# A change to a kernel

A Trainium2 kernel in raw Bass. Each change is traced through the code before it is run; then its result is given, and at the end why.

## The inputs

From the reference program:

~~~python
D_MODEL = 1024
BATCH = 1
SEQ = 256
DEPTH = 2
DEC_BATCH = 1
DEC_SEQ = 64
PAST_LEN = 256
CHUNK = 64
Q_BLOCK = 128
EPS = 1e-6
NEG_INF = -1e30
H_A = 4
DK_A = 32
DV_A = 64
GLA_RANK = 16
GLA_TAU = 16.0
H_D = 4
DK_D = 64
DV_D = 128
H_R = 4
DK_R = 64
DV_R = 64
ROPE_BASE = 10000.0
D_FF = 2816
W_GLA = H_A * DV_A
W_DIFF = H_D * DV_D
W_RET = H_R * DV_R
D_MIX = W_GLA + W_DIFF + W_RET
IN_SPLITS = (GLA_RANK, H_A * DK_A, H_A * DK_A, W_GLA, W_GLA,
             2 * H_D * DK_D, 2 * H_D * DK_D, W_DIFF,
             H_R * DK_R, H_R * DK_R, W_RET, W_RET)
D_IN = 3344
kernel_name = 'hymba_gla_diff_retention_macaron_step'
_drawn_inputs = setup_inputs
def setup_inputs(seed: int = 0) -> dict:
    key = jax.random.key(seed)
    ks = jax.random.split(key, 24)
    f32 = jnp.float32
    def nrm(k, shape, scale):
        return jax.random.normal(k, shape, f32) * scale
    def gain(k, shape):
        return 1.0 + 0.05 * jax.random.normal(k, shape, f32)
    return {
        'x_prompt': nrm(ks[0], (BATCH, SEQ, D_MODEL), 1.0),
        'x_sample': nrm(ks[1], (DEC_BATCH, DEC_SEQ, D_MODEL), 1.0),
        'cache_diff_k': nrm(ks[2], (DEPTH, DEC_BATCH, PAST_LEN, H_D, 2 * DK_D), 1.0),
        'cache_diff_v': nrm(ks[3], (DEPTH, DEC_BATCH, PAST_LEN, H_D, DV_D), 1.0),
        'state_gla': nrm(ks[4], (DEPTH, DEC_BATCH, H_A, DK_A, DV_A), 1.0),
        'state_ret': nrm(ks[5], (DEPTH, DEC_BATCH, H_R, DK_R, DV_R), 1.0),
        'ffn1_norm_pre': gain(ks[6], (DEPTH, D_MODEL)),
        'ffn1_w_up': nrm(ks[7], (DEPTH, D_MODEL, 2 * D_FF), D_MODEL ** -0.5),
        'ffn1_w_down': nrm(ks[8], (DEPTH, D_FF, D_MODEL), D_FF ** -0.5),
        'ffn1_norm_post': gain(ks[9], (DEPTH, D_MODEL)),
        'mix_norm_pre': gain(ks[10], (DEPTH, D_MODEL)),
        'w_in': nrm(ks[11], (DEPTH, D_MODEL, D_IN), D_MODEL ** -0.5),
        'w_gla_a2': nrm(ks[12], (DEPTH, GLA_RANK, H_A * DK_A), GLA_RANK ** -0.5),
        'b_gla_a': nrm(ks[13], (DEPTH, H_A * DK_A), 0.1),
        'gla_norm': gain(ks[14], (DEPTH, H_A, DV_A)),
        'diff_lambda': nrm(ks[15], (DEPTH, 4, DK_D), 0.1),
        'diff_subln': gain(ks[16], (DEPTH, DV_D)),
        'ret_norm': gain(ks[17], (DEPTH, H_R, DV_R)),
        'w_out': nrm(ks[18], (DEPTH, D_MIX, D_MODEL), D_MIX ** -0.5),
        'mix_norm_post': gain(ks[19], (DEPTH, D_MODEL)),
        'ffn2_norm_pre': gain(ks[20], (DEPTH, D_MODEL)),
        'ffn2_w_up': nrm(ks[21], (DEPTH, D_MODEL, 2 * D_FF), D_MODEL ** -0.5),
        'ffn2_w_down': nrm(ks[22], (DEPTH, D_FF, D_MODEL), D_FF ** -0.5),
        'ffn2_norm_post': gain(ks[23], (DEPTH, D_MODEL)),
    }
def setup_inputs(seed=0):
    import zlib
    import numpy as np
    out = dict(_drawn_inputs(seed))
    spreads = {}
    factors = {'diff_lambda': 3.473}
    for name, (base, spread) in spreads.items():
        noise = np.random.default_rng([zlib.crc32(name.encode()), seed]).standard_normal(out[name].shape)
        drawn = base * np.exp(spread * noise) if base else spread * noise
        out[name] = jnp.asarray(drawn.astype(out[name].dtype))
    for name, factor in factors.items():
        out[name] = (out[name] * factor).astype(out[name].dtype)
    return out
~~~

## The kernel

This version passes the check below. Parts that the changes do not touch are left out, as marked.

~~~python
from contextlib import ExitStack
import numpy as np
import concourse.bass as bass
from concourse import mybir
F32 = mybir.dt.float32
F32R = mybir.dt.float32r
U8 = mybir.dt.uint8
ACT = mybir.ActivationFunctionType
ALU = mybir.AluOpType
AX = mybir.AxisListType
P = 128
DEPTH, D, D_FF, D_IN = 2, 1024, 2816, 3344
T_P, T_S, PAST = 256, 64, 256
T = T_P + T_S
# ... lines 15 to 17 left out
EPS = 1e-6
# ... lines 19 to 47 left out
STAT_OF = {"b": 4, "c": 5}
STAT_BANK = {"b": 4, "c": 6}
# ... lines 50 to 53 left out
BIAS_AT = (0, 128, 384)
# ... lines 55 to 57 left out
G_BANK = tuple(v if v < OPENING + 2 else (v - OPENING - 2) % 3 for v in range(N_MIX))
# ... lines 59 to 63 left out
SCHEDULE = (
# ... lines 65 to 82 left out
    + [("att_t", 7), ("att_s", 9), ("att_a", 8), ("stat", "a"), ("root", "a")] + P8[24][:1] + [("att_o", 7), ("tok", 7)] + P8[24][1:]
# ... lines 84 to 86 left out
    + [("lo", 2), ("lo", 3), ("att_t", 10), ("stat", "b"), ("att_o", 10), ("att_t", 11), ("root", "b"), ("out", 0), ("att_o", 11),
       ("squares", "c"), ("spread", 4), ("out", 1), ("stat", "c"), ("lo", 4), ("root", "c"), ("out_low", 1), ("spread", 5), ("lo", 5),
# ... lines 89 to 91 left out
def milestones():
    pe, act, dve, pool = [], [], [], []
    for kind, *arg in SCHEDULE:
# ... lines 95 to 98 left out
        elif kind in ("tok", "ret_kt"):
# ... lines 100 to 123 left out
        elif kind in ("gla_state", "ret_state"):
# ... lines 125 to 128 left out
        elif kind in ("gla_o", "ret_s", "ret_o"):
            pe.append(f"{kind}{n}")
            dve.append(f"{kind}{n}")
        elif kind == "ret_mu":
            pe.append(f"ret_mu{n}")
            dve.append(f"ret_xc{n}")
        elif kind == "ret_dec":
            dve.append("ret_dec")
        elif kind == "att_s":
            pe.append(f"att_s{n}")
            dve.append(f"att_max{n}")
            act.append(f"att_e{n}")
        elif kind == "att_a":
            dve.append(f"att_a{n}")
        elif kind == "att_t":
            pe.append(f"att_t{n}")
            act.append(f"att_t{n}")
        elif kind == "att_o":
            pe.append(f"att_o{n}")
            if n % 3 == 2:
                act.append(f"att_o{n}")
                dve.append(f"att_o{n}")
        elif kind == "squares":
            act.append(f"squares_{n}")
# ... lines 153 to 160 stand in the diff
            pe.append(f"spread{n}")
            dve.append(f"head{n}")
    return {"pe": pe, "act": act, "dve": dve, "pool": pool}
MILESTONES = milestones()
READER = {"tok": ("act", "tok"), "ret_kt": ("act", "ret_kt"), "ketok": ("act", "ketok"), "ret_s": ("dve", "ret_s"),
          "ret_state": ("dve", "ret_state"), "ret_o": ("dve", "ret_o"), "ret_mu": ("dve", "ret_xc"), "stat": ("act", "sqrt_")}
SHARED = [(kind, "" if not arg else arg[0]) for kind, *arg in SCHEDULE
          if kind in READER and (kind, *arg) not in (("stat", "b"), ("stat", "c"))]
def constants():
    parts, at = [], {}
    def add(name, a):
        at[name] = (sum(x.shape[1] for x in parts), a.shape[1])
        parts.append(a.astype(np.float32))
    r = np.arange(P)
    add("ident", np.eye(P))
    add("ones", np.ones((P, 1)))
    add("eps", np.full((P, 1), EPS))
    lam = 0.8 - 0.6 * np.exp(-0.3 * np.arange(DEPTH))
    add("lam", np.tile(np.concatenate([lam, 1.0 - lam])[None, :], (P, 1)))
    add("mean64", np.kron(np.eye(2), np.ones((64, 64))) / 64.0)
    add("head128", np.ones((P, 1)) / 128.0)
    pos = np.concatenate([np.arange(T_P), PAST + np.arange(T_S)]).astype(np.float32)
    inv = np.float32(10000.0) ** (-np.arange(32, dtype=np.float32) / np.float32(32))
    ang = pos[None, :] * inv[r % 32][:, None]
    add("cos", np.cos(ang.astype(np.float32)))
    add("sin", np.sin(ang.astype(np.float32)) * np.where(r % 64 < 32, -1.0, 1.0)[:, None])
# ... lines 187 to 189 left out
    for j in range(2):
        add(f"k_dec{j}", np.exp((last - loc)[None, :] * lg[2 * j + r // 64][:, None]))
    for j in range(2):
        add(f"q_dec{j}", np.exp((np.arange(T_S) + 1.0)[None, :] * lg[2 * j + r // 64][:, None]))
    for h in range(H):
# ... lines 195 to 197 left out
        add(f"dec{h}", np.concatenate([diag, samp, diag, np.exp((dt + 128) * lg[h])], axis=1))
    def bias(qp, kp):
        return np.where(kp[None, :] // 64 <= qp[:, None] // 64, -np.abs(qp[:, None] - kp[None, :]), -1e30)
    b2 = bias(PAST + r % 64, np.concatenate([np.arange(PAST), PAST - 64 + r]))
    b2[:, PAST:PAST + 64] = -1e30
    add("bias", np.concatenate([bias(r, r), bias(128 + r, np.arange(256)), b2], axis=1))
# ... lines 204 to 210 left out
    add("mean", mean.reshape(P, -1))
    add("pick", pick.reshape(P, -1))
# ... lines 213 to 220 left out
def build(nc, ins, outs, table_at):
    ctx = ExitStack()
    with ctx:
# ... lines 224 to 255 left out
            def place(name, shape, dt=F32):
                size = (1 if dt == U8 else 4) * int(np.prod(shape[1:]))
                t = nc.alloc_sbuf_tensor_at(name, shape, dt, offset=here[0])
                here[0] += (size + 31) // 32 * 32
                return t
            return place, here
        place, here = placer(base)
# ... lines 263 to 265 left out
        place, here = placer(region)
# ... lines 267 to 271 left out
        place, here = placer(region)
# ... lines 273 to 276 left out
        place, here = placer(region)
# ... lines 278 to 284 left out
        rk_tok = place("rk_tok", [P, 3, 256])
        dk_tok = place("dk_tok", [P, 3, H, P])
        dv_tok = place("dv_tok", [P, 3, H, P])
        gv_tok = place("gv_tok", [P, 3, 256])
        gk_tok = place("gk_tok", [P, 3, P])
        scores = place("scores", [P, H, 4, P])
        probs = place("probs", [P, 2, 4 * P])
        near = probs[:, :, :].rearrange("p s c -> p (s c)")[:, 0:H * 3 * 64].rearrange("p (h c) -> p h c", h=H)
        probs_t = place("probs_t", [P, 3, P])
        kc_t = place("kc_t", [P, H, PAST])
        vc = place("vc", [P, 2, H * P])
        decay = place("decay", [P, T])
        wgt_0 = place("wgt_0", [P, T])
        qk_0 = place("qk_0", [P, 2, T])
        alr = ssum_x
        wgt = [wgt_0, ssum]
        qk_w = [qk_0, sq_2[:, :].rearrange("p (a t) -> p a t", a=2)]
        s0_a = place("s0_a", [P, 2, P])
        s0_r = place("s0_r", [P, 2, P])
        qz0 = here[0]
        qz = place("qz", [P, 2, 2 * T])
        q_s = place("q_s", [P, T_S])
        q_r = place("q_r", [P, 2, T_S])
        st_a = place("st_a", [P, 2, DV_A])
# ... lines 309 to 314 stand in the diff
        assert here[0] <= nc.sbuf_usable_end, (here[0], nc.sbuf_usable_end)
        kc_raw = scores[:, :, :, :].rearrange("p h b c -> p (h b c)")[:, 0:2 * H * P].rearrange("p (i c) -> p i c", i=2)
        ps = ctx.enter_context(nc.psum_tensor("ps", [P, 8, 512], F32))
        ps_g, ps_m = ps[:, 0:4, :], ps[:, 4:8, :]
        ps_stat, ps_rs = ps[:, 6, :], ps[:, 7, :]
        x_out = const[:, table_at["cos"][0]:table_at["cos"][0] + 3 * D].rearrange("p (i c) -> p i c", i=3)
        def half(i, hf):
            return i, slice(hf * 512, hf * 512 + 512)
        def slot(l, u):
            return (l * UNITS + u) % SLOTS
        def C(name):
            a, n = table_at[name]
            return const[:, a:a + n]
        x_chunk = [sem(f"columns_of_x_loaded{c}") for c in range(KD // 2)]
        ident_loaded, first_consts = sem("identity_loaded"), sem("first_constants_loaded")
        gain_loaded, pads_set = sem("first_gains_loaded"), sem("warm_rows_and_empty_rows_set")
        raw_first = [sem(f"raw_first_half{j}") for j in range(KD // 2)]
        first_hi, first_lo = sem("first_halves_high"), sem("first_halves_low")
        par_loaded, lam_loaded = sem("parameters_loaded"), sem("lambda_and_a2_loaded")
        tables_loaded = sem("tables_loaded")
        pick_loaded = sem("pick_loaded")
        zeroed = sem("a2_and_pick_zeroed")
        states_in = sem("states_in")
        masks_loaded = sem("masks_loaded")
# ... lines 339 to 371 left out
        def mark(who, instruction, name):
            reached[who] = reached[who] % len(MILESTONES[who]) + 1
            assert place_of[who][name] == reached[who], (who, name, MILESTONES[who][reached[who] - 1])
            instruction.then_inc(mix[who], 1)
        def after(e, l, who, name):
            e.wait_ge(mix[who], l * len(MILESTONES[who]) + place_of[who][name])
# ... lines 378 to 384 left out
        def _(sp):
            def load(l, u, s, src, k):
                sp.wait_ge(w_used, l * UNITS + u + 1)
                sp.dma_start(raw[s][:, 0:k * P].rearrange("p (k c) -> p k c", k=k), src).then_inc(raw_in[s], 16)
# ... lines 389 to 483 left out
        def _(pool):
            def add_y(l, m):
                for k in range(1, KD):
                    pool.wait_ge(y_norm, (l * 3 + m) * KD + k + 1)
                    pool.tensor_tensor(x[:, k, :], x[:, k, :], y[:, k, :], ALU.add).then_inc(x_new, 1)
            def first_sum_x():
                for k in range(1, KD - 2):
# ... lines 491 to 493 left out
                    i = pool.tensor_tensor(ssum_x[:, :], y[:, 0, :] if k == 1 else ssum_x[:, :], y[:, k, :], ALU.add)
                    i.then_inc(x_add if k < KD - 3 else x_sum_hi, 1)
            def sum_x(l, n):
                for k in range(5, KD):
# ... lines 498 to 500 left out
                    i = pool.tensor_tensor(ssum_x[:, :], y[:, 4, :] if k == 5 else ssum_x[:, :], y[:, k, :], ALU.add)
# ... lines 502 to 521 left out
            for l in range(DEPTH):
# ... lines 523 to 528 left out
                        pool.wait_ge(w_used, SLOTS + 8 + 5 * i)
                        a, b = FIRST + i * (NCONST - FIRST) // PIECES, FIRST + (i + 1) * (NCONST - FIRST) // PIECES
                        pool.dma_start(const[:, a:b], ins["tables"][:, a:b]).then_inc(tables_loaded, 16)
                    pool.wait_ge(zeroed, 2)
                    for g in range(0, P, 32):
                        rows = slice(g, g + HEAD_ROWS)
                        pool.dma_start(pick[rows, :, :].rearrange("p a b -> p (a b)"), ins["tables"][rows, NCONST:]).then_inc(pick_loaded, 16)
                    pool.wait_ge(w_used, SLOTS + 8 + 5 * PIECES)
                    pool.dma_start(mask[:, :], ins["masks"]).then_inc(masks_loaded, 16)
                pool.wait_ge(w_used, SLOTS + l * UNITS + U_MIX)
                then_pass(pool)
                pool.dma_start(kc_raw, ins["cache_diff_k"][bass.ds(l, 1), 0].rearrange("a (i p) h d -> p (a i) (h d)", p=P)
                               ).then_inc(past_in, 16)
                pool.dma_start(vc[:, :, :], ins["cache_diff_v"][bass.ds(l, 1), 0].rearrange("a (i p) h d -> p (a i) (h d)", p=P)
                               ).then_inc(past_in, 16)
                add_y(l, 0)
                sum_x(l, 1)
                pool.memset(s0_a[:, :, :], 0.0)
                pool.memset(s0_r[:, :, :], 0.0).then_inc(zeroed, 1)
                pool.wait_ge(zeroed, 3 + l)
                for h in range(H):
                    pool.dma_start(s0_a[32 * h:32 * h + 32, h // 2, 64 * (h % 2):64 * (h % 2) + 64], ins["state_gla"][l, 0, h]
                                   ).then_inc(states_in, 16)
                for hh in range(2):
# ... lines 553 to 558 stand in the diff
                for kind, *arg in SCHEDULE:
                    n = arg[0] if arg else None
                    if kind == "past" and n == 1:
                        after(pool, l, "pe", "kct1")
                        then_pass(pool)
                        for b, t in ((0, 0), (1, 64), (2, 0)):
                            i = pool.memset(scores[:, :, b, t:t + 64], 0.0)
                        i.then_inc(mem_set, 1)
                    elif kind == "weight":
                        qk(l, n)
                        if n < 6:
                            dist(l, n + 2)
                    elif kind == "gla_state":
                        after(pool, l, "dve", "gla_state")
                        then_pass(pool)
                        for i, name in enumerate(("prompt", "sample")):
                            pool.dma_start(outs[f"state_gla_{name}"][bass.ds(l, 1), 0].rearrange("a h d v -> (a h d) v"),
                                           st_a[:, i, :]).then_inc(st_stored, 16)
                    elif kind == "tok" and n == 7:
                        after(pool, l, "act", "tok7")
                        then_pass(pool)
                        for t, name in ((dk_tok, "k"), (dv_tok, "v")):
                            o = outs[f"new_{name}_prompt"]
                            pool.dma_start(o[bass.ds(l, 1), 0].rearrange("a (i p) h d -> p (a i) (h d)", p=P),
                                           t[:, 0:2, :, :].rearrange("p i h d -> p i (h d)")).then_inc(kv_stored, 16)
# ... lines 584 to 589 stand in the diff
                        for i, name in enumerate(("prompt", "sample")):
                            pool.dma_start(outs[f"state_ret_{name}"][bass.ds(l, 1), 0].rearrange("a (j h) d v -> (a h d) j v", j=2),
                                           st_r[:, i, :, :]).then_inc(st_stored, 16)
                add_y(l, 1)
                sum_x(l, 2)
                if l < DEPTH - 1:
                    add_y(l, 2)
            for hf in range(2):
                r, c = half(2, hf)
                pool.wait_ge(y_scaled, hf + 1)
                pool.tensor_tensor(x_out[:, r, c], x_out[:, r, c], x_in[:, r, c], ALU.add).then_inc(y_last, 1)
            pool.wait_ge(kv_stored, DEPTH * 4 * 16)
            pool.wait_ge(st_stored, DEPTH * 4 * 16)
        @block.tensor
        def _(pe):
            pe.sem_inc(w_used, SLOTS)
            def product(out, s, blk, xh, xl, first, last):
                w = slice(blk * P, blk * P + P)
                pe.matmul(out, w_h[s][:, w], xl, start=first, stop=False)
                pe.matmul(out, w_l[s][:, w], xh, start=False, stop=False)
                return pe.matmul(out, w_h[s][:, w], xh, start=False, stop=last)
            def low_rank_part(s, bank, k0, k1):
                for k in range(k0, k1):
# ... lines 613 to 656 left out
            def stat_x(l, m):
                pe.wait_ge(x_sum, l * 3 + m + 1)
                pe.matmul(ps_stat[:, 0:T], C("ones").broadcast_to([P, P]), ssum[:, :], start=True, stop=True).then_inc(x_stat, 1)
            def stat_y(l, m):
                pe.wait_ge(y_acc, (l * 3 + m + 1) * (KD - 1) + 2)
                for i in range(3):
                    pe.matmul(ps_stat[:, i:i + 1], ssum[:, TOK[i]:TOK[i] + P], C("ones")[:, 0:1], start=i == 0, stop=False,
                              skip_group_check=True)
                pe.wait_ge(y_sq, (l * 3 + m + 1) * KD)
                for i in range(3):
                    mm = pe.matmul(ps_stat[:, i:i + 1], sq[1][:, TOK[i]:TOK[i] + P], C("ones")[:, 0:1], start=False, stop=True,
                                   skip_group_check=True)
                mm.then_inc(ss_mm, 1)
            def spread(l, m):
                pe.matmul(ps_rs[:, 0:256], C("ident"), const[:, 0:256], start=True, stop=True)
                pe.wait_ge(inv_out, l * 3 + m + 1)
                for i in range(3):
                    mm = pe.matmul(ps_rs[:, TOK[i]:TOK[i] + P], inv[:, i:i + 1].broadcast_to([P, P]), C("ident"),
                                   start=True, stop=True)
                mm.then_inc(rs_mm, 1)
            def keep_busy(n):
                for _ in range(n):
                    pe.matmul(ps_stat[:, 128:384], C("ident"), const[:, 0:256], start=True, stop=True, skip_group_check=True)
# ... lines 680 to 722 left out
            def turned(t, banks, k0, k1, done):
                for k in range(k0, k1):
                    for i in range(3):
                        mm = pe.transpose(ps[:, banks[2 * i + k // 4], (k % 4) * P:(k % 4) * P + P], t[:, k, TOK[i]:TOK[i] + P],
                                          C("ident"))
                    if k % 4 == 3:
                        mm.then_inc(done, 1)
            def turn_x(k):
# ... lines 731 to 734 left out
                for i in (2, 0, 1):
                    mm = pe.transpose(ps[:, X_IN_BANK[k % 3], TOK[i]:TOK[i] + P], x_in[:, i, k * P:(k + 1) * P], C("ident"))
# ... lines 737 to 754 left out
            def first_opening():
# ... lines 756 to 762 left out
                pe.transpose(ps_m[:, 2, 0:2 * KD], par_in[0:2 * KD, :], C("ident")[0:2 * KD, 0:2 * KD]).then_inc(par_mm, 1)
# ... lines 764 to 771 left out
                for t in range(OPENING, OPENING + 2):
# ... lines 773 to 782 left out
                    if t == OPENING:
# ... lines 784 to 786 left out
                        pe.transpose(ps_m[:, 3, 0:ROWS], par_in[0:ROWS, :], C("ident")[0:ROWS, 0:ROWS]).then_inc(par_mm, 1)
# ... lines 788 to 807 left out
            def mixer_step(l, kind, n):
                bank3 = ps[:, 3, :]
                if kind == "past":
                    pe.wait_ge(past_in, (l + 1) * 32)
                    pe.wait_ge(evac, l * GROUPS + G_MIX + OPENING + n + 1)
                    for h in range(H):
                        mm = pe.transpose(ps_m[:, n, h * P:(h + 1) * P], kc_raw[:, n, h * P:(h + 1) * P], C("ident"))
# ... lines 815 to 820 left out
                elif kind == "tok":
                    pe.wait_ge(evac, l * GROUPS + G_MIX + SPLITS[n] + 2)
                    shared_free(l, kind, n)
                    for i in range(3):
                        mm = pe.transpose(bank3[:, i * P:(i + 1) * P], z[:, PLACE[SPLITS[n]], TOK[i]:TOK[i] + P], C("ident"))
# ... lines 826 to 850 left out
                elif kind == "ketok":
                    after(pe, l, "dve", "k_end")
                    shared_free(l, kind)
                    for i in range(3):
                        mm = pe.transpose(bank3[:, i * P:(i + 1) * P], qk_w[0][:, 1, TOK[i]:TOK[i] + P], C("ident"))
# ... lines 856 to 878 left out
                elif kind == "ret_kt":
                    after(pe, l, "dve", "ret_dec")
                    shared_free(l, kind, n)
                    for i in range(3):
                        mm = pe.transpose(bank3[:, i * P:(i + 1) * P], y[:, 4 + n, TOK[i]:TOK[i] + P], C("ident"))
                    mark("pe", mm, f"ret_kt{n}")
                elif kind == "ret_state":
# ... lines 886 to 888 left out
                    for j in range(2):
                        c = slice(j * P, (j + 1) * P)
                        for i in range(2):
                            pe.matmul(bank3[:, 2 * j * P:(2 * j + 1) * P], rk_tok[:, i, c], rv_tok[:, i, c], start=i == 0, stop=i == 1,
                                      skip_group_check=True)
                        mm = pe.matmul(bank3[:, (2 * j + 1) * P:(2 * j + 2) * P], rk_tok[:, 2, c], rv_tok[:, 2, c],
# ... lines 895 to 900 left out
                elif kind == "ret_mu":
                    after(pe, l, "dve", f"ret_o{n}")
                    shared_free(l, kind, n)
                    mark("pe", pe.matmul(bank3[:, 0:T], C("mean64"), y[:, 6 + n, :], start=True, stop=True), f"ret_mu{n}")
# ... lines 905 to 918 left out
                elif kind == "att_t":
                    after(pe, l, "dve", f"att_a{n}")
                    after(pe, l, *(("act", f"att_t{n - 1}") if n else ("dve", "gla_o1")))
                    for kt in range(KEYS[ATT[n][1]]):
                        p = probs[:, n % 2, kt * P:(kt + 1) * P]
                        mm = pe.transpose(ps[:, 6, kt * P:(kt + 1) * P], p, C("ident"))
# ... lines 925 to 930 left out
                        after(pe, l, "dve", f"att_o{n - 1}" if h else "ret_s1")
                    for kt in range(KEYS[b]):
                        v = vc[:, kt, h * P:(h + 1) * P] if b == 2 and kt < 2 else dv_tok[:, kt, h, :]
                        mm = pe.matmul(ps[:, 7, b * P:(b + 1) * P], v, probs_t[:, kt, :], start=b == 0, stop=kt == b, skip_group_check=True)
                    mark("pe", mm, f"att_o{n}")
                elif kind == "stat":
                    after(pe, l, "act", f"squares_{n}")
                    if n == "a":
                        shared_free(l, kind, n)
                    elif n == "b":
                        after(pe, l, "dve", "head2")
                    else:
                        after(pe, l, "act", "att_t11")
                    if n == "a":
                        for pair in SQUARE_PAIRS:
                            for q in pair:
                                half, j = ROW_AT[q][0], list(ROW_AT).index(q)
                                mm = pe.matmul(bank3[half:half + 64, 0:T], C("mean")[:, 64 * j:64 * j + 64], z[:, q, :],
                                               start=pair == SQUARE_PAIRS[0], stop=pair == SQUARE_PAIRS[-1], skip_group_check=True)
                    else:
                        for i in range(3):
                            mm = pe.matmul(ps[:, STAT_BANK[n], T + i:T + i + 1], z[:, STAT_OF[n], TOK[i]:TOK[i] + P], C("head128"), start=True, stop=True,
                                           skip_group_check=True)
# ... lines 954 to 960 stand in the diff
                        mm = pe.matmul(ps[:, bank, 0:T], pick[:, n, :], inv_2[:, :], start=True, stop=True)
                    else:
                        for i in range(3):
                            mm = pe.matmul(ps[:, bank, TOK[i]:TOK[i] + P], inv_h[:, n - 4, i:i + 1].broadcast_to([P, P]), C("ident"),
                                           start=True, stop=True)
                    mark("pe", mm, f"spread{n}")
                elif kind == "out":
                    if n == 0:
                        pe.wait_ge(evac, l * GROUPS + G_MIX + N_MIX)
                        after(pe, l, "act", "tok7")
                    opening_step(l, U_OUT, 2, n, HEAD_ORDER, xw_h, xw_l, ("high",) if n == 1 else ("high", "low"))
                elif kind == "out_low":
                    opening_step(l, U_OUT, 2, n, HEAD_ORDER, xw_h, xw_l, ("low",))
            for l in range(DEPTH):
                ffn(l, U_F1, G_F1, 0, 0, 0)
                opening(l, U_MIX, 1, 1)
                pe.wait_ge(tables_loaded, PIECES * 16)
                pe.wait_ge(pick_loaded, 64)
                for kind, *arg in SCHEDULE:
                    if kind == "part":
                        v, k0, k1 = arg
                        if k0 == 0:
                            pe.wait_ge(w_lo, l * UNITS + U_MIX + v + 1)
# ... lines 984 to 998 left out
        def _(act):
# ... lines 1000 to 1004 left out
            act.preload_act_table(ACT.Sqrt)
            def tile(t, k):
                return t[:, k, :] if isinstance(k, int) else t[:, bass.ds(k, 1), :].rearrange("p a t -> p (a t)")
            def split_hi(l, n, k, src, gain):
                scale = 1.0 if gain is None else gains[l][:, gain, k:k + 1]
                dst = xw_h if gain is None else xn_h
                act.activation(dst[:, k, :], src[:, k, :], ACT.Copy, scale=scale).then_inc(xn_hi, 1)
            def root_x(l, m):
                act.wait_ge(x_stat, l * 3 + m + 1)
                act.activation(sq[0][:, :], ps_stat[:, 0:T], ACT.Sqrt, scale=1.0 / D).then_inc(x_root, 1)
            def root_y(l, m, half):
                act.wait_ge(ss_mm, l * 3 + m + 1)
                act.activation(var[:, 0:3], ps_stat[:, 0:3], ACT.Sqrt, scale=(4.0 if half else 1.0) / D).then_inc(ss_sqrt, 1)
# ... lines 1018 to 1021 left out
            def pre(l, n, norm, m, u0):
# ... lines 1023 to 1038 left out
                act.preload_act_table(ACT.Sqrt)
# ... lines 1040 to 1050 left out
            def ffn(l, u0, norm, n):
                f, phase = norm // 4, norm // 2
                pre(l, n, norm, phase, u0)
                act.preload_act_table(ACT.Silu)
                def up_step(i, q, ahead, late):
# ... lines 1056 to 1059 left out
                    act.activation(gate[q][:, :], gate[q][:, :], ACT.Silu).then_inc(silu, 1)
# ... lines 1061 to 1070 left out
                for v in range(KF - 4, KF):
# ... lines 1072 to 1074 left out
                    act.activation(gate[s][:, :], gate[s][:, :], ACT.Silu).then_inc(silu, 1)
# ... lines 1076 to 1100 left out
                act.preload_act_table(ACT.Sqrt)
                y_tile(l, m + 1, None, phase, 3, 1, norm + 1, SLOTS + l * UNITS + d0 + 3 * m + 6)
                root_y(l, phase, True)
            def mixer_step(l, kind, n):
                bank3 = ps[:, 3, :]
                rows3 = bank3[:, 0:3 * P].rearrange("p (i c) -> p i c", i=3)
# ... lines 1107 to 1110 left out
                elif kind == "tok":
                    dst = dk_tok[:, :, n, :] if n < 4 else dv_tok[:, :, n - 4, :] if n < 8 else \
                        (gv_tok if n < 10 else rv_tok)[:, :, n % 2 * P:(n % 2 + 1) * P]
                    after(act, l, "pe", f"tok{n}")
                    mark("act", act.activation(dst, rows3, ACT.Copy), f"tok{n}")
                elif kind == "logit":
                    after(act, l, "pe", "logit")
                    mark("act", act.activation(wgt[0][:, :], ps[:, 7, 0:T], ACT.Abs, bias=smalls[l][:, C_BIAS:C_BIAS + 1]), "abs")
                    act.drain()
                    act.activation(wgt[0][:, :], wgt[0][:, :], ACT.Exp, scale=-1.0)
                    act.drain()
                    mark("act", act.activation(wgt[0][:, :], wgt[0][:, :], ACT.Ln, bias=1.0), "softplus")
                    hi(act, l, U_MIX + 8)
                    act.preload_act_table(ACT.Exp)
                elif kind == "weight":
                    c = LEVELS[n]
                    w = wgt[n % 2][:, 0:T_P if c >= 64 else T].rearrange("p (b c) -> p b c", c=2 * c)
                    if n < 2:
                        if n == 0:
# ... lines 1130 to 1133 left out
                            act.drain()
                        for b in range(T_P // (2 * c)):
                            ref = 1 if n == 0 else 2 * b
                            for side, scale in ((0, -1.0 / 16), (1, 1.0 / 16)):
                                at = slice((2 * b + side) * c, (2 * b + side + 1) * c)
                                i = act.activation(wgt[n][:, at], decay[:, at], ACT.Exp, scale=scale,
                                                   bias=tiny[:, 20 + 3 * side + ref:21 + 3 * side + ref])
# ... lines 1141 to 1152 left out
                elif kind == "gla_keys":
# ... lines 1154 to 1157 left out
                    act.drain()
                    after(act, l, "pool", "qk6")
                    act.activation(wgt[0][:, 0:T_P], decay[:, 0:T_P], ACT.Exp, scale=-1.0 / 16, bias=tiny[:, 0:1])
                    mark("act", act.activation(wgt[0][:, T_P:T], decay[:, T_P:T], ACT.Exp, scale=-1.0 / 16, bias=tiny[:, 1:2]), "to_end")
# ... lines 1162 to 1169 left out
                elif kind == "att_s":
# ... lines 1171 to 1173 left out
                    for m in range(2 if b < 2 else 1):
                        p = probs[:, s, m * keys:(m + 1) * keys]
                        i = act.activation(p, p, ACT.Exp, bias=tiny[:, 8 + 2 * s + m:9 + 2 * s + m],
                                           accum_out=tiny[:, 12 + 2 * s + m:13 + 2 * s + m])
                    mark("act", i, f"att_e{n}")
                elif kind == "att_t":
                    keys = KEYS[ATT[n][1]]
                    after(act, l, "pe", f"att_t{n}")
                    if n:
                        after(act, l, "pe", f"att_o{n - 1}")
                    mark("act", act.activation(probs_t[:, 0:keys, :], ps[:, 6, 0:keys * P].rearrange("p (k c) -> p k c", c=P),
                                               ACT.Copy), f"att_t{n}")
                elif kind == "att_o":
                    if n % 3 == 2:
                        after(act, l, "pe", f"att_o{n}")
                        mark("act", act.activation(y[:, 2 + n // 3, :], ps[:, 7, 0:T], ACT.Copy), f"att_o{n}")
                elif kind == "squares":
                    act.drain()
                    after(act, l, "dve", {"a": "att_o5", "b": "att_o8", "c": "att_o11"}[n])
                    if n == "a":
                        after(act, l, "dve", "ret_xc1")
                        act.activation(z[:, 0:2, :], y[:, 0:2, :], ACT.Square)
                        act.activation(z[:, 6:8, :], y[:, 6:8, :], ACT.Square)
                        i = act.activation(z[:, 2:4, :], y[:, 2:4, :], ACT.Square)
                    else:
# ... lines 1199 to 1209 stand in the diff
                    mark("act", act.activation(pair, pair, ACT.Silu), f"gates{n}")
                elif kind == "spread":
                    after(act, l, "dve", f"head{n}")
                    split_hi(l, 2, n, y, None)
                elif kind == "ahead":
                    for v in (4, 5):
                        hi(act, l, U_OUT + v)
            for l in range(DEPTH):
                ffn(l, U_F1, 0, 0)
                if l == 0:
                    act.wait_ge(lam_s, 1)
                    act.activation(lam_e[:, :], lam_e[:, :], ACT.Exp).then_inc(lam_s, 1)
                pre(l, 1, 2, 1, U_MIX)
                act.preload_act_table(ACT.Exp)
                for v in (6, 7):
                    hi(act, l, U_MIX + v)
                for kind, *arg in SCHEDULE:
                    if kind == "part":
                        if arg[2] == KD and arg[0] + 5 < N_MIX + OPENING:
                            hi(act, l, U_MIX + arg[0] + 5)
                    else:
                        mixer_step(l, kind, arg[0] if arg else None)
                for v in range(N_OUT):
# ... lines 1233 to 1237 left out
                    if v == 0:
                        act.preload_act_table(ACT.Sqrt)
                    for u in AHEAD_OUT.get(v, ()):
# ... lines 1241 to 1255 left out
        def _(dve):
# ... lines 1257 to 1266 left out
            def other_params():
# ... lines 1268 to 1275 left out
                dve.drain()
            def lambda_sums():
# ... lines 1278 to 1281 left out
                for l in range(DEPTH):
                    dve.tensor_scalar(smalls[l][:, C_ATT1:C_ATT1 + 1], smalls[l][:, C_ATT:C_ATT + 1],
                                      C("lam")[:, DEPTH + l:DEPTH + l + 1], None, ALU.mult)
                dve.drain()
                dve.tensor_reduce(lam_e[:, :], lam_p[:, :, :], axis=AX.X, op=ALU.add).then_inc(lam_s, 1)
            def lambda_final():
# ... lines 1288 to 1291 left out
                dve.drain()
                for l in range(DEPTH):
                    dve.tensor_tensor(smalls[l][:, C_LAM:C_LAM + 1], smalls[l][:, C_LAM:C_LAM + 1], C("lam")[:, l:l + 1], ALU.add)
                dve.drain()
# ... lines 1296 to 1298 left out
                dve.drain()
            def tile(t, k):
                return t[:, k, :] if isinstance(k, int) else t[:, bass.ds(k, 1), :].rearrange("p a t -> p (a t)")
            def split_lo(l, n, k, src, gain, at):
                dve.wait_ge(xn_hi, l * 32 + (8 * n + at + 1))
                if gain is None:
                    i = dve.tensor_tensor(xw_l[:, k, :], src[:, k, :], xw_h[:, k, :], ALU.subtract)
                else:
                    i = dve.scalar_tensor_tensor(xn_l[:, k, :], src[:, k, :], gains[l][:, gain, k:k + 1], xn_h[:, k, :],
                                                 ALU.mult, ALU.subtract)
                i.then_inc(xn_lo, 1)
            def inverse_y(l, m):
                dve.wait_ge(ss_sqrt, l * 3 + m + 1)
                dve.reciprocal(inv[:, 0:3], var[:, 0:3]).then_inc(inv_out, 1)
# ... lines 1313 to 1317 left out
            def post(l, n, norm, copied=None):
                add_first(0)
                dve.drain()
                dve.tensor_tensor(x[:, 0, :], x[:, 0, :], y[:, 0, :], ALU.add).then_inc(x_new, 1)
# ... lines 1322 to 1329 left out
            def sum_x(l, m):
                dve.wait_ge(sq_x, (l * 3 + m) * KD + 4)
                dve.scalar_tensor_tensor(ssum[:, :], y[:, 0, :], D * EPS / P, y[:, 1, :], ALU.add, ALU.add)
                dve.drain()
                dve.tensor_tensor(ssum[:, :], ssum[:, :], y[:, 2, :], ALU.add)
                dve.drain()
                dve.tensor_tensor(ssum[:, :], ssum[:, :], y[:, 3, :], ALU.add)
                dve.drain()
                dve.wait_ge(x_sum_hi, l * 3 + m + 1)
                dve.tensor_tensor(ssum[:, :], ssum[:, :], ssum_x[:, :], ALU.add).then_inc(x_sum, 1)
            def root_x(l, m):
                dve.wait_ge(x_root, l * 3 + m + 1)
                dve.reciprocal(rs[:, :], sq[0][:, :])
                dve.drain()
            def first_begin():
# ... lines 1345 to 1354 left out
                dve.scalar_tensor_tensor(ssum[:, :], y[:, KD - 2, :], D * EPS / P, y[:, KD - 1, :], ALU.add, ALU.add)
                dve.drain()
                dve.wait_ge(x_sum_hi, 1)
                dve.tensor_tensor(ssum[:, :], ssum[:, :], ssum_x[:, :], ALU.add).then_inc(x_sum, 1)
# ... lines 1359 to 1366 left out
            def add_square(l, m, phase, b):
                dve.drain()
                dve.wait_ge(y_sq, l * 3 * KD + (m + (phase * KD + 1)))
                dve.tensor_tensor(ssum[:, :], ssum[:, :], sq[b][:, :], ALU.add).then_inc(y_acc, 1)
            def ffn(l, u0, g0, norm):
                f, phase = norm // 4, norm // 2
                def up_step(i, q, ahead, late):
# ... lines 1374 to 1379 left out
                    dve.drain()
# ... lines 1381 to 1395 left out
                for v in range(KF - 4, KF):
# ... lines 1397 to 1401 left out
                    dve.drain()
# ... lines 1403 to 1407 left out
                dve.memset(ssum[:, :], D * EPS / P)
# ... lines 1409 to 1426 left out
            def rows_out(l, m):
                dve.wait_ge(ss_sqrt, l * 3 + m + 1)
                dve.reciprocal(inv[:, 0:3], var[:, 0:3]).then_inc(inv_out, 1)
                dve.drain()
                dve.wait_ge(x_turned, 6)
                for hf in range(2):
                    dve.wait_ge(y_turn, hf + 1)
                    for i in range(2):
                        r, c = half(i, hf)
                        dve.scalar_tensor_tensor(x_out[:, r, c], ps[:, Y_BANK[2 * i + hf], :], inv[:, i:i + 1], x_out[:, r, c],
                                                 ALU.mult, ALU.add).then_inc(y_rows, 1)
            def mixer_step(l, kind, n):
                bank3 = ps[:, 3, :]
                if kind == "logit":
                    after(dve, l, "act", "abs")
                    mark("dve", dve.tensor_scalar(qk_w[0][:, 0, :], ps[:, 7, 0:T], smalls[l][:, C_BIAS:C_BIAS + 1], 0.0, ALU.add, ALU.min),
                         "minus")
                elif kind == "decay":
                    dve.drain()
                    after(dve, l, "act", "softplus")
                    dve.tensor_tensor(qk_w[0][:, 1, :], qk_w[0][:, 0, :], wgt[0][:, :], ALU.subtract)
                    dve.drain()
                    one = C("ones").broadcast_to([P, T_P])
                    la = qk_w[0][:, 1, :]
                    dve.tensor_tensor_scan(decay[:, 0:T_P], one[:, 0:T_P], la[:, 0:T_P], 0.0, ALU.mult, ALU.add)
                    mark("dve", dve.tensor_tensor_scan(decay[:, T_P:T], one[:, 0:T_S], la[:, T_P:T], 0.0, ALU.mult, ALU.add),
                         "decay")
                elif kind == "level":
# ... lines 1455 to 1459 left out
                    elif n == 1:
                        dve.drain()
# ... lines 1462 to 1465 left out
                    else:
                        dve.drain()
# ... lines 1468 to 1484 left out
                elif kind == "gla_state":
                    after(dve, l, "pe", "gla_state")
                    dve.wait_ge(states_in, (l + 1) * 96)
                    for h in range(H):
                        r, c = slice(32 * h, 32 * h + 32), slice(64 * h, 64 * h + 64)
                        dve.tensor_copy(st_a[r, 0, :], ps[r, 4, c])
                        i = dve.scalar_tensor_tensor(st_a[r, 1, :], s0_a[r, h // 2, 64 * (h % 2):64 * (h % 2) + 64], tiny[r, 3:4], ps[r, 4, 256 + 64 * h:320 + 64 * h],
                                                     ALU.mult, ALU.add)
# ... lines 1493 to 1496 left out
                elif kind == "att_s":
# ... lines 1498 to 1502 left out
                    bias = C("bias")[:, BIAS_AT[b]:BIAS_AT[b] + keys].rearrange("p (o c) -> p o c", o=1).broadcast_to([P, maps, keys])
# ... lines 1504 to 1506 left out
                    dve.scalar_tensor_tensor(pr, bias, 2.0 ** (-8.0 * (h + 1) / H),
                                             ps[:, 4:4 + maps, 0:keys], ALU.mult, ALU.add)
                    dve.drain()
                    mark("dve", dve.tensor_reduce(tiny[:, 8 + 2 * s:8 + 2 * s + maps], pr, axis=AX.X, op=ALU.max, negate=True),
                         f"att_max{n}")
                elif kind == "att_a":
# ... lines 1513 to 1518 left out
                    dve.reciprocal(inv_p[:, 0:maps], tiny[:, 12 + 2 * s:12 + 2 * s + maps])
                    dve.drain()
                    if b < 2:
                        p1 = probs[:, s, keys:2 * keys]
                        dve.tensor_scalar(p1, p1, inv_p[:, 1:2], smalls[l][:, C_LAM:C_LAM + 1], ALU.mult, ALU.mult)
                        dve.drain()
# ... lines 1525 to 1528 left out
                elif kind == "att_o":
                    if n % 3 == 2:
                        after(dve, l, "act", f"att_o{n}")
                        v = y[:, 2 + n // 3, T_P:T]
                        mark("dve", dve.tensor_tensor(v, v, ps[:, 7, T:T + T_S], ALU.add), f"att_o{n}")
                elif kind == "rot":
                    zt, t = z[:, RQ + n, :], y[:, n, :]
                    dve.wait_ge(turned_halves[n // 2], (l + 1) * 64)
                    dve.tensor_tensor(t, t, C("sin"), ALU.mult)
                    dve.tensor_tensor(zt, zt, C("cos"), ALU.mult)
                    dve.drain()
                    mark("dve", dve.tensor_tensor(zt, zt, t, ALU.add), f"rot{n}")
                elif kind == "ret_dec":
                    dve.drain()
                    for j in range(2):
                        dve.tensor_tensor(q_r[:, j, :], z[:, RQ + j, T_P:T], C(f"q_dec{j}"), ALU.mult)
                    for j in range(2):
                        i = dve.tensor_tensor(y[:, 4 + j, :], z[:, RK + j, :], C(f"k_dec{j}"), ALU.mult)
                    mark("dve", i, "ret_dec")
                elif kind == "ret_s":
                    after(dve, l, "pe", f"ret_s{n}")
                    for hh, bank in ((0, 3), (1, 7)):
                        i = dve.tensor_tensor(scores_r[:, 2 * n + hh, :, :].rearrange("p b c -> p (b c)"), ps[:, bank, :],
                                              C(f"dec{2 * n + hh}"), ALU.mult)
                    mark("dve", i, f"ret_s{n}")
                elif kind == "ret_state":
                    after(dve, l, "pe", "ret_state")
                    for j in range(2):
                        for hh in range(2):
                            r = slice(64 * hh, 64 * hh + 64)
                            g = float((1.0 - 2.0 ** (-5.0 - (2 * j + hh))) ** T_S)
                            at = 2 * j * P + 64 * hh
                            dve.tensor_copy(st_r[r, 0, j, :], bank3[r, at:at + 64])
                            i = dve.scalar_tensor_tensor(st_r[r, 1, j, :], s0_r[r, j, 64 * hh:64 * hh + 64], g, bank3[r, at + P:at + P + 64],
                                                         ALU.mult, ALU.add)
                    mark("dve", i, "ret_state")
                elif kind == "ret_o":
                    after(dve, l, "pe", f"ret_o{n}")
                    mark("dve", dve.tensor_copy(y[:, 6 + n, :], bank3[:, 0:T]), f"ret_o{n}")
                elif kind == "ret_mu":
                    dve.drain()
# ... lines 1570 to 1586 stand in the diff
                    if n == 5:
                        after(dve, l, "act", "att_o11")
                    i = dve.scalar_tensor_tensor(y[:, n, :], y[:, n, :], smalls[l][:, gains_at[n]:gains_at[n] + 1],
                                                 ps[:, 4 + HEAD_ORDER.index(n) % 2, 0:T], ALU.mult, ALU.mult)
                    if n in (0, 1, 6, 7):
                        dve.drain()
                        after(dve, l, "act", f"gates{n // 6}")
                        i = dve.tensor_tensor(y[:, n, :], y[:, n, :], z[:, PLACE[GR + n if n < 2 else RG + n - 6], :], ALU.mult)
                    mark("dve", i, f"head{n}")
                elif kind == "lo":
                    split_lo(l, 2, n, y, None, HEAD_ORDER.index(n))
                elif kind == "ahead":
                    for v in (4, 5):
                        lo(dve, l, U_OUT + v)
            for l in range(DEPTH):
                if l == 0:
                    first_begin()
                else:
                    begin(l, 0, 0, 0, U_F1)
                ffn(l, U_F1, G_F1, 0)
                begin(l, 1, 2, 1, U_MIX)
                if l == 0:
                    dve.wait_ge(masks_loaded, 16)
                    then_pass(dve)
                    dve.wait_ge(tables_loaded, PIECES * 16)
                def z_tile(v):
                    src = ps[:, G_BANK[v], 0:T]
                    scale = DK_A ** -0.5 if v - 1 == GQ else 0.125 if v - 1 in DQ + (RK, RK + 1) else None
                    dve.wait_ge(w_used, SLOTS + l * UNITS + U_MIX + v + 1)
                    if v == 0:
                        dve.tensor_tensor(alr[:, :], src, rs[:, :], ALU.mult).then_inc(evac, 1)
                    elif v - 1 in DQ:
                        b = DQ.index(v - 1) % 2
                        dve.scalar_tensor_tensor(qz[0:64, b, 0:T], src[0:64, :], scale, rs[0:64, :], ALU.mult, ALU.mult)
                        dve.scalar_tensor_tensor(qz[64:128, b, T:T + T_S], src[64:128, T_P:T], scale, rs[64:128, T_P:T],
                                                 ALU.mult, ALU.mult)
                        dve.scalar_tensor_tensor(qz[64:128, b, T + T_S:2 * T], src[64:128, 0:T_P], scale, rs[64:128, 0:T_P],
                                                 ALU.mult, ALU.mult).then_inc(evac, 1)
                    elif scale is None:
                        dve.tensor_tensor(z[:, PLACE[v - 1], :], src, rs[:, :], ALU.mult).then_inc(evac, 1)
                    else:
                        dve.scalar_tensor_tensor(z[:, PLACE[v - 1], :], src, scale, rs[:, :], ALU.mult, ALU.mult).then_inc(evac, 1)
# ... lines 1629 to 1642 left out
                dve.memset(ssum[:, :], D * EPS / P)
                for v in range(N_OUT):
                    if v < KD - 1:
                        add_square(l, v, 1, v % 2)
                    for u in AHEAD_OUT.get(v, ()):
# ... lines 1648 to 1683 left out
~~~

## The check

Each version is built for the chip and then run in the instruction-level simulator with its race detector on. The run must end, and the outputs must be finite and agree with the reference within bounds. A version can fail by a data race, a semaphore race, a deadlock, NaN or inf, wrong values, a read of memory that it has not written, or a refusal by the build. The simulator fills memory that was never written with NaN and refuses most reads of bytes that still belong to an earlier tile.

## Change 1, to the kernel above

~~~diff
--- before.py
+++ after.py
@@ -153,8 +153,12 @@
         elif kind == "stat":
             pe.append(f"ms_{n}")
         elif kind == "root":
-            act.append(f"sqrt_{n}")
-            dve.append(f"inv_{n}")
+            if n == "a":
+                act.append("sqrt_a")
+                dve.append("inv_a")
+            else:
+                dve.append(f"var_{n}")
+                pool.append(f"inv_{n}")
         elif kind == "gates":
             act.append(f"gates{n}")
         elif kind == "spread":
@@ -309,6 +313,7 @@
         st_r = place("st_r", [P, 2, 2, DV_R])
         tiny = place("tiny", [P, 32])
         var_h = place("var_h", [P, 2, 3])
+        minus_half = place("minus_half", [P, 3])
         inv_h = place("inv_h", [P, 2, 3])
         root_a, inv_a = qz[:, 0, 0:T], qz[:, 0, T:2 * T]
         inv_2 = nc.alloc_sbuf_tensor_at("inv_2", [P, T], F32R, offset=qz0)
@@ -553,6 +558,7 @@
                     pool.dma_start(s0_r[64 * hh:64 * hh + 64, :, 64 * hh:64 * hh + 64],
                                    ins["state_ret"][l, 0].rearrange("(j h) d v -> h d j v", j=2)[hh]).then_inc(states_in, 16)
                 pool.memset(qz[:, :, :], 0.0)
+                pool.memset(minus_half[:, :], -0.5)
                 pool.memset(gk_tok[:, 2, :], 0.0)
                 pool.memset(rk_tok[:, 2, :], 0.0)
                 pool.memset(near[:, :, :], 0.0)
@@ -584,6 +590,10 @@
                             o = outs[f"new_{name}_sample"]
                             pool.dma_start(o[bass.ds(l, 1), 0].rearrange("a p h d -> p (a h d)"),
                                            t[64:128, 2, :, :].rearrange("p h d -> p (h d)")).then_inc(kv_stored, 16)
+                    elif kind == "root" and n != "a":
+                        after(pool, l, "dve", f"var_{n}")
+                        mark("pool", pool.tensor_tensor(inv_h[:, STAT_OF[n] - 4, :], var_h[:, STAT_OF[n] - 4, :], minus_half[:, :], ALU.pow),
+                             f"inv_{n}")
                     elif kind == "ret_state":
                         after(pool, l, "dve", "ret_state")
                         then_pass(pool)
@@ -954,7 +964,7 @@
                     mark("pe", mm, f"ms_{n}")
                 elif kind == "spread":
                     j = HEAD_ORDER.index(n)
-                    after(pe, l, "dve", {4: "inv_b", 5: "inv_c"}.get(n, "inv_a"))
+                    after(pe, l, *{4: ("pool", "inv_b"), 5: ("pool", "inv_c")}.get(n, ("dve", "inv_a")))
                     after(pe, l, "dve", f"head{HEAD_ORDER[j - 2]}" if j >= 2 else "att_max11")
                     bank = 4 + j % 2
                     if n in ROW_AT:
@@ -1199,11 +1209,9 @@
                         i = act.activation(z[:, STAT_OF[n], :], y[:, STAT_OF[n], :], ACT.Square)
                     mark("act", i, f"squares_{n}")
                 elif kind == "root":
-                    dst, src = (root_a, bank3[:, 0:T]) if n == "a" else (var_h[:, STAT_OF[n] - 4, :], ps[:, STAT_BANK[n], T:T + 3])
-                    after(act, l, "pe", f"ms_{n}")
-                    mark("act", act.activation(dst, src, ACT.Sqrt, bias=C("eps")), f"sqrt_{n}")
-                    if n == "c":
-                        act.preload_act_table(ACT.Silu)
+                    if n == "a":
+                        after(act, l, "pe", "ms_a")
+                        mark("act", act.activation(root_a, bank3[:, 0:T], ACT.Sqrt, bias=C("eps")), "sqrt_a")
                 elif kind == "gates":
                     pair = z[:, PLACE[RG if n else GR]:PLACE[RG if n else GR] + 2, :]
                     act.wait_ge(evac, l * GROUPS + G_MIX + N_MIX)
@@ -1570,17 +1578,18 @@
                     after(dve, l, "pe", f"ret_mu{n}")
                     mark("dve", dve.tensor_tensor(y[:, 6 + n, :], y[:, 6 + n, :], bank3[:, 0:T], ALU.subtract), f"ret_xc{n}")
                 elif kind == "root":
-                    after(dve, l, "act", f"sqrt_{n}")
                     if n == "a":
+                        after(dve, l, "act", "sqrt_a")
                         dve.reciprocal(inv_a, root_a)
                         dve.drain()
                         dve.tensor_copy(inv_2[:, :], inv_a)
                         dve.drain()
                         for r in (slice(32, 64), slice(96, P)):
                             i = dve.tensor_tensor(inv_2[r, :], inv_a[r, :], inv_2[r, :], ALU.subtract)
+                        mark("dve", i, "inv_a")
                     else:
-                        i = dve.reciprocal(inv_h[:, STAT_OF[n] - 4, :], var_h[:, STAT_OF[n] - 4, :])
-                    mark("dve", i, f"inv_{n}")
+                        after(dve, l, "pe", f"ms_{n}")
+                        mark("dve", dve.tensor_scalar(var_h[:, STAT_OF[n] - 4, :], ps[:, STAT_BANK[n], T:T + 3], EPS, None, ALU.add), f"var_{n}")
                 elif kind == "spread":
                     gains_at = (C_GLA, C_GLA + 1, C_ATT1, C_ATT1, C_ATT1, C_ATT1, C_RET, C_RET + 1)
                     after(dve, l, "pe", f"spread{n}")
~~~

### Trace

1. Hunks in order.
- `milestones()`: root "a" keeps `sqrt_a` (act) and `inv_a` (dve); "b"/"c" become `var_n` (dve) and `inv_n` (pool).
- Placement: new `minus_half`, [P, 3] fp32, 12 bytes padded to 32, between `var_h` and `inv_h`; `inv_h` moves up 32 bytes.
- Pool: a memset of `minus_half` to -0.5 in each layer.
- Pool schedule loop: new branch for root "b"/"c", a `tensor_tensor` with `ALU.pow` into `inv_h`.
- PE `spread`: waits on pool for heads 4 and 5, on dve `inv_a` otherwise.
- ACT root: only "a" remains; the sqrt of b/c and the Silu preload go.
- DVE root: "a" gets its own mark; b/c add EPS from PSUM banks 4 and 6, columns 320..322, into `var_h`.

2. Milestone counting. `mark` asserts that the name is next in that engine's list. Each engine walks `SCHEDULE` in order, and the lists are built from the same walk. DVE marks `inv_a` at root a, `var_b` at root b, `var_c` at root c, matching the list. ACT marks `sqrt_a` only, as listed. Pool formerly marked the `qk` steps; `inv_b` and `inv_c` are appended at the root entries and marked at the same entries. `after` computes `l * len(MILESTONES[who]) + place_of`, so the longer pool list and shorter act list rescale by themselves. Does a wait still name `sqrt_b` or dve `inv_b`? `SHARED` excludes `("stat", "b")` and `("stat", "c")`, so its `"sqrt_"` prefix only makes `sqrt_a`. The spread wait is changed to pool. No printed line uses an old name; lines 339 to 371 are left out.

3. New branch in the pool chain: `elif kind == "root" and n != "a"`. It stands after the tok 7 branch and before ret_state. For "b", `STAT_OF["b"] - 4` is 0; for "c" it is 1; both index the size-2 dim of `var_h` and `inv_h`. All three operands are [P, 3] fp32 in SBUF.

4. Legality. GpSimd may not touch PSUM: the PSUM read is on DVE, and pool takes `var_h` and `minus_half`, both SBUF. DVE's `tensor_scalar(..., EPS, None, ALU.add)` has the argument shape of the `C_ATT1` line, with an immediate, one PSUM input of 4-byte dtype and an SBUF output. Is `ALU.pow` accepted as a tensor-tensor op on Pool? The Trainium skill does not say; no printed line forbids it. This stays a residual risk, not a finding.

5. Who writes `minus_half` before its first read? `pool.memset(minus_half[:, :], -0.5)` runs in layer l before `for kind, *arg in SCHEDULE`, over all 128 partitions and 3 columns. The read is by the same engine at root b. Could core k start the pow before its memset share ended? Per the Trainium skill's GPSIMD page, core k serves partitions 16k..16k+15 of every instruction and takes N+1 after its share of N; the hazard named there is reading partitions of a different core. Here both cover the same partitions. A semaphore path also lies between: the later scores memset does `i.then_inc(mem_set, 1)`, and the pool `qk6` milestone is waited on by ACT in `gla_keys`, long before attention reaches `var_b`, on which the pow waits. Ordered.

6. Could the memset clobber a live overlaid buffer? It sits directly after the `qz` memset, behind `pool.wait_ge(w_used, SLOTS + l * UNITS + U_MIX)`, `then_pass(pool)` and `add_y(l, 0)`. Its neighbours `var_h` and `inv_h` already occupy that tail. The 32-byte growth faces the assert on `nc.sbuf_usable_end`; the total cannot be formed from the printed lines.

7. Chain for b. PE `stat b` waits for `squares_b` and dve `head2`, writes bank 4 columns 320..322 and marks `ms_b`. DVE waits for `ms_b`, writes `var_h[:, 0, :]`, marks `var_b`. Pool waits for `var_b`, writes `inv_h[:, 0, :]`, marks `inv_b`. PE `spread 4` waits for pool `inv_b`. Each hop is an instruction-attached increment.

8. Bank 4 conflict: can PE write bank 4 while DVE reads it at `var_b`? The printed schedule gives PE att_o 10 (bank 7), att_t 11 (bank 6), out 0 (bank left out) and att_o 11 before spread 4. Spread 4 stands behind `inv_b`, hence behind `var_b`. Out 0's place relative to the read is what it was for the ACT sqrt.

9. Bank 6 for c: `stat c` waits for act `att_t11`, so the last ACT read of bank 6 is over before PE writes. DVE then reads at `var_c`. Next writers, such as `stat_y` and the next layer's `att_t0`, follow spread 5 on PE, which waits for `inv_c`, hence for `var_c`. No DVE read overlaps an ACT read of either bank.

10. Removed ACT waits: ACT no longer waits for `ms_b` and `ms_c`. What did they protect? PE reads `z[:, 4]` and `z[:, 5]` there. Later printed ACT writes are `split_hi` into `xw_h`, which waits for dve `head{n}`, and `gates`, which rewrites the GR and RG rows. `squares` overwrites rows 0..7, and the heads read those rows later; so they are likely not rows 4 or 5. For head 4 the chain ms_b, var_b, inv_b, spread4, head4 still precedes. Closed, save for the left-out `PLACE`.

11. Silu preload: it set the table before `gates`. Without it the load falls at the first Silu; the skill's ScalarE page says the compiler back end puts a load before every activation that needs one, so values do not change.

12. Deadlock: DVE root b waits for `ms_b`, which needs `squares_b` and `head2`, both earlier. Formerly DVE waited for ACT, which waited for the same `ms_b`. Pool at root b waits only for `var_b`; its tok 7 entry stands earlier and waits for act `tok7`, which does not depend on pool's root. PE spread 4 and 5 follow root b and root c in the schedule. The ret_state store depends on dve only. No cycle.

13. Second layer: `var_h` is rewritten at l = 1 after layer 0's pow, via `inv_b`, spread4, head4 on DVE. `inv_h` is rewritten by pool after waiting for layer 1's `var_b`, itself behind layer 1's PE `ms_b`, whose in-order queue comes after layer 0's spread. `minus_half` is rewritten at l = 1 behind Pool's `y_norm` waits in `add_y(l, 1)`, which come after PE's spread 5 and so after its wait for `inv_c`.

14. Values: `head128` gives the mean square; formerly 1/sqrt(mean + EPS), now (mean + EPS)^-0.5. The base is at least about 1e-6, so no NaN arises.

15. Weighing: no fault was found. The riskiest new access is pool's read of `var_h`, closed by `after(pool, l, "dve", f"var_{n}")`, with the PE side closed by the new `("pool", "inv_b")` wait. What remains is the builder's view of pow on Pool and the left-out lines. The forecast is a pass.

Verdict before the run: it passes the check (chance of passing: 83 in 100).

### Result

The version passed the check.

## Why change 1 passed

A near version produced NaN or inf:

~~~text
NonfiniteError: inv_h_97 has 16384 nan elements, 100%
~~~

From that version to this one:

~~~diff
--- before.py
+++ after.py
@@ -158,4 +158,5 @@
                 dve.append("inv_a")
             else:
+                dve.append(f"var_{n}")
                 pool.append(f"inv_{n}")
         elif kind == "gates":
@@ -591,9 +592,7 @@
                                            t[64:128, 2, :, :].rearrange("p h d -> p (h d)")).then_inc(kv_stored, 16)
                     elif kind == "root" and n != "a":
-                        after(pool, l, "pe", f"ms_{n}")
-                        v = var_h[:, STAT_OF[n] - 4, :]
-                        pool.tensor_scalar(v, minus_half[:, :], EPS, None, ALU.add)
-                        pool.drain()
-                        mark("pool", pool.tensor_tensor(inv_h[:, STAT_OF[n] - 4, :], v, minus_half[:, :], ALU.pow), f"inv_{n}")
+                        after(pool, l, "dve", f"var_{n}")
+                        mark("pool", pool.tensor_tensor(inv_h[:, STAT_OF[n] - 4, :], var_h[:, STAT_OF[n] - 4, :], minus_half[:, :], ALU.pow),
+                             f"inv_{n}")
                     elif kind == "ret_state":
                         after(pool, l, "dve", "ret_state")
@@ -1589,4 +1588,7 @@
                             i = dve.tensor_tensor(inv_2[r, :], inv_a[r, :], inv_2[r, :], ALU.subtract)
                         mark("dve", i, "inv_a")
+                    else:
+                        after(dve, l, "pe", f"ms_{n}")
+                        mark("dve", dve.tensor_scalar(var_h[:, STAT_OF[n] - 4, :], ps[:, STAT_BANK[n], T:T + 3], EPS, None, ALU.add), f"var_{n}")
                 elif kind == "spread":
                     gains_at = (C_GLA, C_GLA + 1, C_ATT1, C_ATT1, C_ATT1, C_ATT1, C_RET, C_RET + 1)
~~~

The change could most easily have broken where the mean square leaves PSUM. The Trainium skill's PSUM page says GpSimd cannot touch PSUM, so Pool cannot fetch the statistic itself. The line that keeps it right is on DVE: `dve.tensor_scalar(var_h[:, STAT_OF[n] - 4, :], ps[:, STAT_BANK[n], T:T + 3], EPS, None, ALU.add)`. It puts mean square plus EPS, which is positive, into `var_h`, and Pool waits for `var_{n}` before the pow.

The near version had no such line. Its Pool branch waited for `ms_{n}` but never used the bank: `pool.tensor_scalar(v, minus_half[:, :], EPS, None, ALU.add)` made v = -0.5 + 1e-6 = -0.499999, and a negative base to the power -0.5 is NaN. That rule is arithmetic applied to the code.

The message fits: `inv_h` itself holds 128 × 2 × 3 = 768 elements, while 16384 = 128 × 128 is the size of the operand `inv_h[:, n - 4, i:i + 1].broadcast_to([P, P])`. So the NaN was likely caught when PE's `spread` read it, all of it because every partition had the same base. PE's wait for pool `inv_b` or `inv_c` orders that read after the pow.

The trace in hindsight. Steps 4, 7 and 14 decided it: PSUM is read on DVE, each hop has its wait, and the base is positive. Step 10's list of later ACT writes is incomplete: after root b, ACT also writes `y[:, 5, :]` at `att_o` 11 and `z[:, 5, :]` at `squares` c. Its conclusion holds, since `stat` b reads only `z[:, 4, :]` and `stat` c waits for `squares_c`.

The result settles two doubts for the build and simulator: `ALU.pow` in a Pool `tensor_tensor` is accepted, and the extra 32 bytes fit. A chip run is not run.

Steps resting on left-out lines include 8 (bank of `out` 0), 9 (which passes over `out_low` 1, between `stat` c and `spread` 5, bank also unprinted), 10 (`PLACE`), and 12 (the places of `squares` b and `spread` 2 in the schedule).

To carry over. When a step moves to Pool, trace each input value back to its producer: a PSUM value needs a DVE or ACT copy into SBUF first, and a wait on the PE milestone alone does not bring the data in.
